# A change to a kernel

A Trainium2 kernel in Tile for eight cores. Each change is traced through the code before it is run; then its result is given, and at the end why.

## The reference

~~~python
import jax, jax.numpy as jnp
from jax import lax
import numpy as np
D_MODEL = 1024
BATCH = 1
SEQ = 2048
DEPTH = 1
CONV_WIDTH = D_MODEL
CONV_KERNEL = 31
HEAD_DIM = 64
N_Q_HEADS = 16
N_KV_HEADS = 4
GROUP = N_Q_HEADS // N_KV_HEADS
ATTN_WIDTH = N_Q_HEADS * HEAD_DIM
KV_WIDTH = N_KV_HEADS * HEAD_DIM
WINDOW = 128
BLOCK = 128
ROPE_THETA = 10000.0
RMS_EPS = 1e-5
LN_EPS = 1e-5
N_BRANCHES = 2
SECTION_WIDTHS = (
    2 * CONV_WIDTH,
    CONV_WIDTH,
    ATTN_WIDTH,
    KV_WIDTH,
    KV_WIDTH,
    ATTN_WIDTH,
    N_BRANCHES * D_MODEL,
)
SPLIT_POINTS = tuple(int(v) for v in np.cumsum(SECTION_WIDTHS)[:-1])
IN_WIDTH = sum(SECTION_WIDTHS)
kernel_name = "hybrid_conformer_conv_swa_sink_gated_block"
def rmsnorm(x, g):
    xf = x.astype(jnp.float32)
    y = xf * lax.rsqrt(jnp.mean(xf * xf, axis=-1, keepdims=True) + RMS_EPS)
    return (y * g.astype(jnp.float32)).astype(x.dtype)
def layernorm(x, g, b):
    xf = x.astype(jnp.float32)
    mu = jnp.mean(xf, axis=-1, keepdims=True)
    var = jnp.mean(jnp.square(xf - mu), axis=-1, keepdims=True)
    y = (xf - mu) * lax.rsqrt(var + LN_EPS)
    return (y * g.astype(jnp.float32) + b.astype(jnp.float32)).astype(x.dtype)
def rope(t, pos):
    inv_freq = ROPE_THETA ** (-jnp.arange(0, HEAD_DIM, 2, dtype=jnp.float32) / HEAD_DIM)
    ang = pos.astype(jnp.float32)[:, None] * inv_freq[None, :]
    cos = jnp.cos(ang)[None, :, None, :]
    sin = jnp.sin(ang)[None, :, None, :]
    tf = t.astype(jnp.float32)
    t1, t2 = jnp.split(tf, 2, axis=-1)
    out = jnp.concatenate([t1 * cos - t2 * sin, t2 * cos + t1 * sin], axis=-1)
    return out.astype(t.dtype)
def conformer_conv(glu_in, w_dw, b_dw, ln_g, ln_b):
    a, b = jnp.split(glu_in, 2, axis=-1)
    h = a * jax.nn.sigmoid(b)
    h = lax.conv_general_dilated(
        h, w_dw[:, None, :].astype(h.dtype), window_strides=(1,),
        padding=[(CONV_KERNEL - 1, 0)],
        dimension_numbers=("NWC", "WIO", "NWC"),
        feature_group_count=CONV_WIDTH) + b_dw
    h = layernorm(h, ln_g, ln_b)
    return jax.nn.silu(h)
def sliding_window_attention(q, k, v, sinks):
    B, S = q.shape[0], q.shape[1]
    nb = S // BLOCK
    qb = q.reshape(B, nb, BLOCK, N_KV_HEADS, GROUP, HEAD_DIM)
    def band(t):
        tb = t.reshape(B, nb, BLOCK, N_KV_HEADS, HEAD_DIM)
        prev = jnp.pad(tb, ((0, 0), (1, 0), (0, 0), (0, 0), (0, 0)))[:, :-1]
        return jnp.concatenate([prev, tb], axis=2)
    kb, vb = band(k), band(v)
    scores = jnp.einsum("bnqhgd,bnkhd->bnhgqk", qb, kb).astype(jnp.float32) * (HEAD_DIM ** -0.5)
    qi = jnp.arange(BLOCK)[:, None]
    kj = jnp.arange(2 * BLOCK)[None, :]
    rel = qi + BLOCK - kj
    in_window = (rel >= 0) & (rel < WINDOW)
    key_pos = jnp.arange(nb)[:, None, None] * BLOCK - BLOCK + kj[None]
    mask = in_window[None] & (key_pos >= 0)
    scores = jnp.where(mask[None, :, None, None], scores, jnp.float32(-1e30))
    sink = sinks.astype(jnp.float32).reshape(N_KV_HEADS, GROUP)[None, None, :, :, None, None]
    m = jnp.maximum(jnp.max(scores, axis=-1, keepdims=True), sink)
    p = jnp.exp(scores - m)
    denom = jnp.sum(p, axis=-1, keepdims=True) + jnp.exp(sink - m)
    probs = (p / denom).astype(v.dtype)
    out = jnp.einsum("bnhgqk,bnkhd->bnqhgd", probs, vb)
    return out.reshape(B, S, ATTN_WIDTH)
def setup_float32(seed: int = 0) -> dict:
    key = jax.random.key(0)
    ks = jax.random.split(key, 13)
    f32 = jnp.float32
    x = jax.random.normal(ks[0], (BATCH, SEQ, D_MODEL), f32)
    norm_g = 1.0 + 0.02 * jax.random.normal(ks[1], (DEPTH, D_MODEL), f32)
    w_in = jax.random.normal(ks[2], (DEPTH, D_MODEL, IN_WIDTH), f32) * D_MODEL ** -0.5
    conv_dw_w = jax.random.normal(ks[3], (DEPTH, CONV_KERNEL, CONV_WIDTH), f32) * CONV_KERNEL ** -0.5
    conv_dw_b = 0.02 * jax.random.normal(ks[4], (DEPTH, CONV_WIDTH), f32)
    conv_ln_g = 1.0 + 0.02 * jax.random.normal(ks[5], (DEPTH, CONV_WIDTH), f32)
    conv_ln_b = 0.02 * jax.random.normal(ks[6], (DEPTH, CONV_WIDTH), f32)
    w_conv_out = jax.random.normal(ks[7], (DEPTH, CONV_WIDTH, D_MODEL), f32) * CONV_WIDTH ** -0.5
    attn_sinks = 0.5 * jax.random.normal(ks[8], (DEPTH, N_Q_HEADS), f32)
    w_attn_out = jax.random.normal(ks[9], (DEPTH, ATTN_WIDTH, D_MODEL), f32) * ATTN_WIDTH ** -0.5
    w_out = jax.random.normal(ks[10], (DEPTH, D_MODEL, D_MODEL), f32) * D_MODEL ** -0.5
    final_norm_g = 1.0 + 0.02 * jax.random.normal(ks[11], (D_MODEL,), f32)
    return {"x": x, "norm_g": norm_g, "w_in": w_in, "conv_dw_w": conv_dw_w,
            "conv_dw_b": conv_dw_b, "conv_ln_g": conv_ln_g, "conv_ln_b": conv_ln_b,
            "w_conv_out": w_conv_out, "attn_sinks": attn_sinks, "w_attn_out": w_attn_out,
            "w_out": w_out, "final_norm_g": final_norm_g}
def reference_float32(x, norm_g, w_in, conv_dw_w, conv_dw_b, conv_ln_g, conv_ln_b,
              w_conv_out, attn_sinks, w_attn_out, w_out, final_norm_g):
    B, S = x.shape[0], x.shape[1]
    pos = jnp.arange(S, dtype=jnp.int32)
    for l in range(DEPTH):
        h = rmsnorm(x, norm_g[l])
        proj = jnp.einsum("bsd,de->bse", h, w_in[l])
        glu_in, conv_gate, q, k, v, attn_gate, merge_logits = jnp.split(proj, SPLIT_POINTS, axis=-1)
        c = conformer_conv(glu_in, conv_dw_w[l], conv_dw_b[l], conv_ln_g[l], conv_ln_b[l])
        y_conv = jnp.einsum("bsc,cd->bsd", c * jax.nn.silu(conv_gate), w_conv_out[l])
        q = rope(q.reshape(B, S, N_Q_HEADS, HEAD_DIM), pos)
        k = rope(k.reshape(B, S, N_KV_HEADS, HEAD_DIM), pos)
        v = v.reshape(B, S, N_KV_HEADS, HEAD_DIM)
        a = sliding_window_attention(q, k, v, attn_sinks[l])
        y_attn = jnp.einsum("bsa,ad->bsd", a * jax.nn.silu(attn_gate), w_attn_out[l])
        gates = jax.nn.sigmoid(merge_logits)
        g_conv, g_attn = jnp.split(gates, 2, axis=-1)
        merged = g_conv * y_conv + g_attn * y_attn
        x = x + jnp.einsum("bsd,de->bse", merged, w_out[l])
    return rmsnorm(x, final_norm_g)
_drawn_inputs = setup_float32
def setup_float32(seed=0):
    import zlib
    import numpy as np
    out = dict(_drawn_inputs(seed))
    spreads = {}
    factors = {'norm_g': 8.0,
     'conv_dw_b': 25.215,
     'conv_ln_g': 108.55,
     'conv_ln_b': 106.38,
     'attn_sinks': 200.0,
     'final_norm_g': 22.616}
    for name, (base, spread) in spreads.items():
        noise = np.random.default_rng([zlib.crc32(name.encode()), seed]).standard_normal(out[name].shape)
        drawn = base * np.exp(spread * noise) if base else spread * noise
        out[name] = __import__('jax').numpy.asarray(drawn.astype(out[name].dtype))
    for name, factor in factors.items():
        out[name] = (out[name] * factor).astype(out[name].dtype)
    return out
def setup_inputs():
    return {k: jnp.asarray(v).astype(jnp.bfloat16) for k, v in setup_float32(0).items()}
def reference(**inputs):
    out = reference_float32(**{k: v.astype(jnp.float32) for k, v in inputs.items()})
    return jax.tree.map(lambda v: v.astype(jnp.bfloat16), out)
~~~

## The kernel

This version passes the check below.

~~~python
import contextlib
import ml_dtypes
import numpy as np
import concourse.bass as bass
import concourse.tile as tile
from concourse import mybir
from concourse.libnrt import PhysicalAddress, logical_to_physical_core_id
from concourse.replica_groups import get_dma_mask_from_physical
BF = mybir.dt.bfloat16
F32 = mybir.dt.float32
U32 = mybir.dt.uint32
ACT = mybir.ActivationFunctionType
ALU = mybir.AluOpType
AX = mybir.AxisListType
P = 128
D = 1024
S = 2048
R = 256
KT = 8
HALO = 128
ROWS = R + HALO
GPAD = 292
HN = 286
C_GATE, C_Q, C_K, C_V, C_AG, C_MC, C_MA = 2048, 3072, 4096, 4352, 4608, 5632, 6656
def input_shard_spec():
    return {}
def _tables():
    pos = np.arange(S, dtype=np.float32)
    inv = (10000.0 ** (-np.arange(0, 64, 2, dtype=np.float32) / 64)).astype(np.float32)
    ang = pos[None, :] * inv[:, None]
    cos = np.tile(np.cos(ang), (4, 1)).astype(np.float32)
    sin = np.tile(np.sin(ang), (4, 1)).astype(np.float32)
    perm = np.zeros((P, P), np.float32)
    for m in range(P):
        if m % 64 < 32:
            perm[m + 32, m] = -1.0
        else:
            perm[m - 32, m] = 1.0
    ident = np.eye(P, dtype=np.float32)
    q = np.arange(P)[:, None]
    j = np.arange(P)[None, :]
    upper = (j > q).astype(np.float32)
    m32 = (np.arange(P)[:, None] % 32 == np.arange(32)[None, :]).astype(np.float32) * 0.5
    consts = np.concatenate([ident, perm, upper.T, m32], axis=1).astype(ml_dtypes.bfloat16)
    sel = np.stack([(np.arange(P)[:, None] % n) == (np.arange(P)[None, :] % n) for n in (64, 32)], axis=1).astype(np.float32) / D
    core = np.zeros((8, P, 2), np.float32)
    core[:7, :, 0] = 1.0
    core[0, :, 1] = -1e30
    return cos, sin, consts, upper, core, sel
def kernel(tc, ins, outs):
    nc = tc.nc
    V, A, G, PE = nc.vector, nc.scalar, nc.gpsimd, nc.tensor
    cos_np, sin_np, consts_np, upper_np, core_np, sel_np = _tables()
    consts_d = nc.inline_tensor(consts_np, name="consts_tab")
    cos_d = nc.inline_tensor(cos_np, name="cos_tab")
    sin_d = nc.inline_tensor(sin_np, name="sin_tab")
    upper_d = nc.inline_tensor(upper_np.astype(np.uint32), name="upper_tab")
    sel_d = nc.inline_tensor(sel_np, name="sel_tab")
    core_d = nc.inline_tensor(core_np, name="core_tab")
    x_d = ins["x"].rearrange("b s d -> (b s) d")
    w_in = ins["w_in"].rearrange("o (kt p) e -> p (o kt) e", p=P)
    out_d = outs[0].rearrange("b s d -> (b s) d")
    ET = mybir.EngineType
    with contextlib.ExitStack() as es:
        cpool = es.enter_context(tc.tile_pool(name="const", bufs=1))
        apool = es.enter_context(tc.tile_pool(name="act", bufs=1))
        tpool = es.enter_context(tc.tile_pool(name="tmp", bufs=2))
        wpool = es.enter_context(tc.tile_pool(name="w", bufs=7))
        ps = es.enter_context(tc.tile_pool(name="ps", bufs=4, space=bass.MemoryType.PSUM))
        ps2 = es.enter_context(tc.tile_pool(name="ps2", bufs=3, space=bass.MemoryType.PSUM))
        ps3 = es.enter_context(tc.tile_pool(name="ps3", bufs=1, space=bass.MemoryType.PSUM))
        dpool = es.enter_context(tc.tile_pool(name="dram", bufs=1, space=bass.MemoryType.DRAM))
        def psum(shape, dt=F32):
            return ps.tile(shape, dt, name="mm", tag="mm")
        def psum2(shape, dt=F32):
            return ps2.tile(shape, dt, name="at", tag="at")
        def psum3(shape, dt=F32):
            return ps3.tile(shape, dt, name="tp", tag="tp")
        def ftmp(n=R, dt=F32):
            return tpool.tile([P, n], dt, name="f", tag="f", bufs=6)
        order = ["b0", "a0", "b1", "a1", "kv", "q0", "q1", "g0", "mc0", "g1", "mc1", "c0", "ma0", "c1", "ma1",
                 "wa0", "wa1", "wc0", "wc1", "wo0", "wo1"]
        w_src = {"b0": 1024, "b1": 1536, "a0": 0, "a1": 512, "kv": C_K, "q0": C_Q, "q1": C_Q + 512, "g0": C_AG, "g1": C_AG + 512,
                 "c0": C_GATE, "c1": C_GATE + 512, "mc0": C_MC, "mc1": C_MC + 512, "ma0": C_MA, "ma1": C_MA + 512}
        w_out3 = {"wa": "w_attn_out", "wc": "w_conv_out", "wo": "w_out"}
        chunks = {}
        def load(nm, parts=1):
            t = wpool.tile([P, KT, 512], BF, name="wch", tag="wch")
            if nm in w_src:
                src = w_in[:, :, w_src[nm]:w_src[nm] + 512]
            else:
                src = ins[w_out3[nm[:2]]].rearrange("o (t p) e -> p (o t) e", p=P)[:, :, int(nm[2]) * 512:int(nm[2]) * 512 + 512]
            n = 512 // parts
            chunks[nm] = t
            return [lambda q=nc.sync, i=i: q.dma_start(out=t[:, :, i * n:(i + 1) * n], in_=src[:, :, i * n:(i + 1) * n])
                    for i in range(parts)]
        def load_next():
            for nm in order:
                if nm not in chunks:
                    load(nm)[0]()
                    return
        hT = apool.tile([P, KT, R], BF, name="hT")
        hg = apool.tile([P, KT, R + 4], BF, name="hg", tag="hg")
        hgt = apool.tile([P, KT, 32], BF, name="hgt")
        hgd = dpool.tile([D, GPAD], BF, name="hgd")
        kr = apool.tile([P, 2, ROWS], BF, name="kr")
        vt = apool.tile([P, 3, 256], BF, name="vt")
        def proj(out, nm, o, r0, n):
            w = chunks[nm]
            for k in range(KT):
                PE.matmul(out, lhsT=w[:, k, o:o + P], rhs=hT[:, k, r0:r0 + n], start=(k == 0), stop=(k == KT - 1))
        def glu_evac(i, pb, pa):
            tb = ftmp()
            A.activation(out=tb[:], in_=pb[:], func=ACT.Tanh, scale=0.5)
            V.scalar_tensor_tensor(out=hg[:, i, 0:R], in0=tb[:], scalar=1.0, in1=pa[:], op0=ALU.add, op1=ALU.mult)
        with tc.manual_schedule(engines={ET.PE, ET.SP, ET.DVE, ET.Activation, ET.Pool}):
            warm = cpool.tile([P, 512], BF, name="warm")
            V.memset(warm[:], 0.0)
            eps = cpool.tile([P, 1], F32, name="eps")
            V.memset(eps[:], 1e-5)
            wps = psum2([P, 512])
            def warmup(n):
                for _ in range(n):
                    PE.matmul(wps[:], lhsT=warm[:, 0:P], rhs=warm[:], start=True, stop=True)
            lb, la = load("b0", 2), load("a0", 2)
            cb = cpool.tile([P, 3 * P + 32], BF, name="cb")
            nc.scalar.dma_start(out=cb[:], in_=consts_d[:, :])
            ident, perm, upT, m32 = cb[:, 0:P], cb[:, P:2 * P], cb[:, 2 * P:3 * P], cb[:, 3 * P:]
            ngrow = cpool.tile([8, P], BF, name="ngrow")
            nc.scalar.dma_start(out=ngrow[:], in_=ins["norm_g"].rearrange("o (t p) -> (o t) p", p=P))
            dum = cpool.tile([P, 1], F32, name="dum")
            A.activation(out=dum[:], in_=eps[:], func=ACT.Sqrt)
            wt = apool.tile([P, D], BF, name="wt", tag="wt")
            V.memset(wt[:], 0.0)
            vrow = cpool.tile([24, P], BF, name="vrow")
            for i, nm in enumerate(["conv_dw_b", "conv_ln_g", "conv_ln_b"]):
                G.dma_start(out=vrow[8 * i:8 * i + 8, :], in_=ins[nm].rearrange("o (t p) -> (o t) p", p=P))
            dw = ins["conv_dw_w"].rearrange("o k c -> (o k) c")
            for s in range(4):
                n = 8 if s < 3 else 7
                G.dma_start(out=wt[32 * s:32 * s + n, :], in_=dw[s:s + 4 * (n - 1) + 1:4, :])
            G.memset(hg[:, :, R:R + 4], 0.0)
            halo = contextlib.ExitStack()
            hx = halo.enter_context(tc.collective(replica_groups=[list(range(8))], shared_outs=[hgd[:], kr[:], vt[:]],
                                                  sems=4, alternate_barrier_sems=True))
            pid = nc.sync.partition_id()
            own = pid * R
            xt = apool.tile([P, 2, D], BF, name="xt", tag="xt")
            core_t = cpool.tile([P, 2], F32, name="core_t")
            nc.sync.dma_start(out=xt[:, 0, :], in_=x_d[bass.ds(own, P), :])
            lb[0]()
            nc.sync.dma_start(out=xt[:, 1, :], in_=x_d[bass.ds(own + P, P), :])
            la[0]()
            nc.sync.dma_start(out=core_t[:], in_=core_d[bass.ds(pid, 1), :, :].rearrange("o p c -> p (o c)"))
            lb[1]()
            la[1]()
            for _ in range(3):
                load_next()
            ropet = cpool.tile([P, 2, R], F32, name="ropet")
            nc.sync.dma_start(out=ropet[:, 0, :], in_=cos_d[:, bass.ds(own, R)])
            nc.sync.dma_start(out=ropet[:, 1, :], in_=sin_d[:, bass.ds(own, R)])
            up_u = cpool.tile([P, P], U32, name="up_u")
            nc.sync.dma_start(out=up_u[:], in_=upper_d[:, :])
            skb = cpool.tile([P, 16], BF, name="skb")
            nc.sync.dma_start(out=skb[:], in_=ins["attn_sinks"].broadcast_to([P, 16]))
            load_next()
            xr = apool.tile([P, 3 * 512 + 2 * 256], BF, name="xr")
            fg = cpool.tile([P, 512 + 256], BF, name="fg")
            sel = cpool.tile([P, 2, P], F32, name="sel")
            ones = cpool.tile([P, P], BF, name="ones")
            V.memset(ones[:], 1.0 / 1024)
            warmup(13)
            gv = cpool.tile([P, 4, KT], F32, name="gv")
            ng, bdw, lng, lnb = gv[:, 0, :], gv[:, 1, :], gv[:, 2, :], gv[:, 3, :]
            vps = psum3([P, 8], BF)
            PE.transpose(vps[:], ngrow[:], ident[0:8, 0:8])
            ss = cpool.tile([P, 2], F32, name="ss")
            xns = {}
            def norm_a(j):
                junk = tpool.tile([P, D], BF, name="junk", tag="junk", bufs=1)
                A.activation(out=junk[:], in_=xt[:, j, :], func=ACT.Square, accum_out=ss[:, j:j + 1])
                sq = tpool.tile([P, 1], F32, name="sq", tag="sq")
                A.activation(out=sq[:], in_=ss[:, j:j + 1], func=ACT.Sqrt, scale=1.0 / D, bias=eps[:, 0:1])
                rs = tpool.tile([P, 1], F32, name="rs", tag="rs")
                V.reciprocal(out=rs[:], in_=sq[:])
                xn = tpool.tile([P, D], BF, name="xn", tag="xn")
                for hf in range(2):
                    cs = slice(hf * 512, hf * 512 + 512)
                    V.tensor_scalar(out=xn[:, cs], in0=xt[:, j, cs], scalar1=rs[:, 0:1], scalar2=None, op0=ALU.mult)
                xns[j] = xn
            def norm_b(j):
                tp = psum2([P, KT, P], BF)
                for k in range(KT):
                    PE.transpose(tp[:, k, :], xns[j][:, k * P:(k + 1) * P], ident)
                for hf in range(2):
                    ks = slice(hf * 4, hf * 4 + 4)
                    V.tensor_tensor(out=hT[:, ks, j * P:(j + 1) * P], in0=tp[:, ks, :],
                                    in1=ng[:, ks].unsqueeze(2).broadcast_to([P, 4, P]), op=ALU.mult)
            tiles = [(psum([P, R]), psum([P, R])) for _ in range(2)]
            def first(ab, i, r0, n):
                proj(tiles[i][ab][:, r0:r0 + n], ("b0", "a0")[ab], i * P, r0, n)
            def first2(ab, r0, n):
                w = chunks[("b0", "a0")[ab]]
                for k in range(KT):
                    for i in range(2):
                        PE.matmul(tiles[i][ab][:, r0:r0 + n], lhsT=w[:, k, i * P:i * P + P], rhs=hT[:, k, r0:r0 + n],
                                  start=(k == 0), stop=(k == KT - 1))
            norm_a(0)
            V.tensor_copy(out=ng, in_=vps[:])
            norm_b(0)
            norm_a(1)
            first2(0, 0, P)
            norm_b(1)
            first2(1, 0, P)
            first2(0, P, P)
            first(1, 0, P, P)
            first(1, 1, P, P)
            for i in range(2):
                glu_evac(i, *tiles[i])
            vps2 = psum3([P, 24], BF)
            PE.transpose(vps2[:], vrow[:], ident[0:24, 0:24])
            V.tensor_copy(out=gv[:, 1:4, :].rearrange("p a b -> p (a b)"), in_=vps2[:])
            wsh = apool.tile([P, 32, 32], BF, name="wsh", tag="wsh")
            V.transpose(out=wsh[:].rearrange("p g t -> p (g t)"), in_=wt[:])
            wc = apool.tile([P, 32, 8, 32], BF, name="wc", tag="wcb")
            def wc_part(eng, q):
                eng.tensor_tensor(out=wc[:, q * 4:q * 4 + 4],
                                  in0=wsh[:, q * 4:q * 4 + 4, 0:8].unsqueeze(3).broadcast_to([P, 4, 8, 32]),
                                  in1=m32.unsqueeze(1).unsqueeze(1).broadcast_to([P, 4, 8, 32]), op=ALU.mult)
            for q in range(6):
                wc_part(G, q)
        ms = es.enter_context(contextlib.ExitStack())
        ms.enter_context(tc.manual_schedule(engines={ET.PE, ET.SP}))
        hsh = apool.tile([P, 32, HN], BF, name="hsh", tag="hsh")
        def shift_wr(i0, n):
            nc.sync.dma_start(out=hgd[i0 * P:(i0 + n) * P, 32:GPAD].rearrange("(t p) c -> p t c", p=P), in_=hg[:, i0:i0 + n, :])
            V.tensor_scalar(out=hgt[:, i0:i0 + n, :], in0=hg[:, i0:i0 + n, R - 32:R], scalar1=core_t[:, 0:1], scalar2=None, op0=ALU.mult)
        def shift_rd(i0, n):
            for s in range(4):
                nc.sync.dma_start(out=hsh[32 * s:32 * s + 32, i0 * 4:(i0 + n) * 4, :],
                                  in_=hgd[i0 * P:(i0 + n) * P, s:s + HN].rearrange("(g c) t -> c g t", c=32))
        for i in range(2, 8):
            pb = psum([P, R])
            proj(pb[:], f"b{i // 4}", i % 4 * P, 0, R)
            pa = psum([P, R])
            proj(pa[:], f"a{i // 4}", i % 4 * P, 0, R)
            glu_evac(i, pb, pa)
            if i == 2:
                wc_part(V, 6)
            if i == 4:
                wc_part(V, 7)
            if i == 3:
                shift_wr(0, 4)
                load_next()
            if i == 7:
                shift_wr(4, 4)
        def exchange(q0, sends):
            incs = set()
            for arm in tc.SwitchCoreId([ET.Pool]):
                rank = arm.logical % 8
                base = arm.logical - rank
                phys = [logical_to_physical_core_id(base + r, arm.node_id_4, trn_type="TRN2") for r in range(8)]
                dst = PhysicalAddress.from_phys(phys[(rank + 1) % 8])
                mask = 0xffff
                for r in range(8):
                    mask &= get_dma_mask_from_physical(phys[r], phys[(r + 1) % 8])
                incs.add(bin(mask).count("1"))
                for q, pairs in enumerate(sends, q0):
                    hx.remote_dma_fused([bass.RemoteDMATransfer(
                        dma_engine_mask=mask, pieces=[
                            ([bass.Src(i_)], [bass.Dst(o_, rid=dst.rid, pnc=dst.pnc, write_sem=hx.sems[q].sem)])
                            for o_, i_ in pairs])])
            (n,) = incs
            for q, pairs in enumerate(sends, q0):
                hx.wait_inc(hx.sems[q], n, acquire=[o_ for o_, _ in pairs], expected_ns=6000 if q0 else None)
        exchange(0, [[(hgd[i * P:(i + 1) * P, 0:32], hgt[:, i, :]) for i in range(h, h + 4)] for h in (0, 4)])
        shift_rd(0, 4)
        shift_rd(4, 4)
        qr = apool.tile([P, 8, R], BF, name="qr", tag="wsh")
        kd = apool.tile([P, 2, ROWS], BF, name="kd", tag="wt")
        vd = apool.tile([P, 2, 256], BF, name="vd")
        def rope_a(pq, n):
            qb = tpool.tile([P, n], BF, name="qb", tag="qb")
            A.activation(out=qb[:], in_=pq, func=ACT.Copy)
            return qb
        def rope_b(dst, pq, qb, eng):
            n = R
            pr = psum2([P, n])
            PE.matmul(pr[:], lhsT=perm, rhs=qb[:], start=True, stop=True)
            t1, t2 = ftmp(n), ftmp(n)
            V.tensor_tensor(out=t1[:], in0=pq, in1=ropet[:, 0, :], op=ALU.mult)
            V.tensor_tensor(out=t2[:], in0=pr[:], in1=ropet[:, 1, :], op=ALU.mult)
            eng.tensor_tensor(out=dst, in0=t1[:], in1=t2[:], op=ALU.add)
        pend = []
        def flush():
            while pend:
                rope_b(*pend.pop(0))
        for kk in range(2):
            pk = psum([P, R])
            proj(pk[:], "kv", kk * P, 0, R)
            flush()
            pend.append((kr[:, kk, HALO:ROWS], pk[:], rope_a(pk[:], R), V))
        for j in range(2):
            pv = psum([P, 256])
            for k in range(KT):
                PE.matmul(pv[:], lhsT=hT[:, k, j * P:(j + 1) * P], rhs=chunks["kv"][:, k, 256:512], start=(k == 0), stop=(k == KT - 1))
            flush()
            A.activation(out=vt[:, j + 1, :], in_=pv[:], func=ACT.Copy, scale=2.0)
        exchange(2, [[(kr[:, kk, 0:HALO], kr[:, kk, R:ROWS]) for kk in range(2)], [(vt[:, 0, :], vt[:, 2, :])]])
        halo.close()
        for _ in range(5):
            load_next()
        for hh in range(8):
            pq = psum([P, R])
            proj(pq[:], f"q{hh // 4}", hh % 4 * P, 0, R)
            flush()
            pend.append((qr[:, hh, :], pq[:], rope_a(pq[:], R), G))
            if hh % 4 == 3:
                load_next()
        for kk in range(2):
            A.activation(out=kd[64:128, kk, :], in_=kr[0:64, kk, :], func=ACT.Copy)
            V.tensor_copy(out=kd[0:64, kk, :], in_=kr[64:128, kk, :])
        G.tensor_tensor(out=vd[:], in0=vt[:, 0:2, :], in1=vt[:, 1:3, :], op=ALU.subtract)
        sk = cpool.tile([P, 16], F32, name="sk")
        V.tensor_copy(out=sk[:].rearrange("p (g h t) -> p g h t", g=4, h=2), in_=skb[:].rearrange("p (g t h) -> p g h t", g=4, h=2))
        nsk = cpool.tile([P, 16], F32, name="nsk")
        V.tensor_scalar(out=nsk[:], in0=sk[:], scalar1=-1.0, scalar2=None, op0=ALU.mult)
        hgb = cpool.tile([P, 2, KT], F32, name="hgb")
        V.tensor_scalar(out=hgb[:], in0=gv[:, 2:4, :], scalar1=0.5, scalar2=None, op0=ALU.mult)
        sgc = apool.tile([P, KT, R], BF, name="sgc")
        sga = apool.tile([P, KT, R], BF, name="sga")
        oT = apool.tile([P, KT, R], BF, name="oT")
        def gate(dst, nm, i):
            pg = psum([P, R])
            proj(pg[:], f"{nm}{i // 4}", i % 4 * P, 0, R)
            flush()
            tg_ = ftmp()
            A.activation(out=tg_[:], in_=pg[:], func=ACT.Tanh, scale=0.5)
            V.scalar_tensor_tensor(out=dst, in0=tg_[:], scalar=1.0, in1=pg[:], op0=ALU.add, op1=ALU.mult)
            if i % 4 == 3:
                load_next()
        for r_, n, nq, xo_, fo in ((0, 64, 1, 0, 0), (P, 64, 2, 512, None), (64, 32, 2, 1536, 512)):
            w = n * 8
            for j in range(P // n):
                nc.sync.dma_start(out=xr[n * j:n * j + n, xo_:xo_ + nq * w].rearrange("r (q c) -> r q c", c=w),
                                  in_=x_d[bass.ds(own + r_, nq * n), j * w:j * w + w].rearrange("(q r) c -> r q c", r=n))
                if fo is not None:
                    nc.sync.dma_start(out=fg[n * j:n * j + n, fo:fo + w],
                                      in_=ins["final_norm_g"].rearrange("(o d) -> o d", o=1)[:, j * w:j * w + w].broadcast_to([n, w]))
        nc.sync.dma_start(out=sel[:], in_=sel_d[:, :, :])
        def hi(off, fn, *args):
            with tc.high_priority(offset=off):
                return fn(*args)
        def attn_a(rt, g):
            sts = [psum2([P, 2, 256]), psum2([P, 2, 256])]
            for t in range(2):
                for half in range(2):
                    lo = 64 * half
                    PE.matmul(sts[half][:, t, :], lhsT=qr[lo:lo + 64, 2 * g + t, rt * P:(rt + 1) * P],
                              rhs=(kr if g % 2 == half else kd)[lo:lo + 64, g // 2, rt * P:rt * P + 256], start=True, stop=True,
                              skip_group_check=True)
            mx = tpool.tile([P, 4], F32, name="mx", tag="mx")
            for half in range(2):
                st = sts[half]
                if rt == 0:
                    V.tensor_scalar(out=st[:, :, 0:P], in0=st[:, :, 0:P], scalar1=core_t[:, 1:2], scalar2=None, op0=ALU.add)
                V.copy_predicated(out=st[:, :, P:256], mask=up_u[:].unsqueeze(1).broadcast_to([P, 2, P]), data=st[:, :, 0:P])
                V.tensor_reduce(out=mx[:, half * 2:half * 2 + 2], in_=st[:, :, P:256], axis=AX.X, op=ALU.max)
            nb = tpool.tile([P, 4], F32, name="nb", tag="nb")
            V.scalar_tensor_tensor(out=nb[:], in0=mx[:], scalar=-0.125, in1=nsk[:, g * 4:g * 4 + 4], op0=ALU.mult, op1=ALU.min)
            esk = tpool.tile([P, 4], F32, name="esk", tag="esk")
            V.tensor_tensor(out=esk[:], in0=sk[:, g * 4:g * 4 + 4], in1=nb[:], op=ALU.add)
            pb = tpool.tile([P, 4, P], BF, name="pb", tag="pb")
            dn = tpool.tile([P, 4], F32, name="dn", tag="dn")
            for half in range(2):
                for t in range(2):
                    c = half * 2 + t
                    A.activation(out=pb[:, c, :], in_=sts[half][:, t, P:256], func=ACT.Exp, scale=0.125,
                                 bias=nb[:, c:c + 1], accum_out=dn[:, c:c + 1])
            A.activation(out=esk[:], in_=esk[:], func=ACT.Exp)
            V.tensor_tensor(out=dn[:], in0=dn[:], in1=esk[:], op=ALU.add)
            V.reciprocal(out=dn[:], in_=dn[:])
            pn = tpool.tile([P, 4, P], BF, name="pn", tag="pn")
            for c in range(4):
                V.tensor_scalar(out=pn[:, c, :], in0=pb[:, c, :], scalar1=dn[:, c:c + 1], scalar2=None, op0=ALU.mult)
            return pn
        def attn_b(pn):
            tp = psum3([P, 4, P], BF)
            for h in range(4):
                PE.transpose(tp[:, h, :], pn[:, h, :], ident)
            pp = tpool.tile([P, 4, P], BF, name="pp", tag="pp")
            pc = tpool.tile([P, 4, P], BF, name="pc", tag="pc")
            V.tensor_tensor(out=pp[:], in0=tp[:], in1=upT.unsqueeze(1).broadcast_to([P, 4, P]), op=ALU.mult)
            A.activation(out=pc[:], in_=tp[:], func=ACT.Copy)
            return pp, pc
        def attn_c(rt, g, pp, pc):
            po = psum3([P, 2, P])
            for half in range(2):
                lo = half * 64
                PE.matmul(po[lo:lo + 64, :, :], lhsT=vd[:, rt, g * 64:g * 64 + 64], rhs=pp[:, 2 * half:2 * half + 2, :], start=True, stop=False)
            for half in range(2):
                lo = half * 64
                PE.matmul(po[lo:lo + 64, :, :], lhsT=vt[:, rt + 1, g * 64:g * 64 + 64], rhs=pc[:, 2 * half:2 * half + 2, :], start=False, stop=True)
            V.tensor_tensor(out=oT[:, g * 2:g * 2 + 2, rt * P:(rt + 1) * P], in0=po[:],
                            in1=sga[:, g * 2:g * 2 + 2, rt * P:(rt + 1) * P], op=ALU.mult)
        cv = apool.tile([P, KT, R], BF, name="cv", tag="xt")
        cq = apool.tile([P, KT, R], BF, name="cq", tag="cq")
        mg = apool.tile([P, 2, KT, R], BF, name="mg")
        cT = apool.tile([P, KT, R], BF, name="cT", tag="hg")
        mu = cpool.tile([P, R], F32, name="mu")
        var = cpool.tile([P, R], F32, name="var")
        def conv(i):
            pc = psum([P, R])
            for tg in range(8):
                for j in range(4):
                    g = 4 * i + j
                    PE.matmul(pc[32 * j:32 * j + 32, :], lhsT=wc[:, g, tg, :],
                              rhs=hsh[:, g, 2 + 4 * tg:2 + 4 * tg + R], start=(tg == 0), stop=(tg == 7))
            A.activation(out=cv[:, i, :], in_=pc[:], func=ACT.Identity, bias=bdw[:, i:i + 1])
            G.tensor_tensor(out=cq[:, i, :], in0=cv[:, i, :], in1=cv[:, i, :], op=ALU.mult)
        def stats():
            pm = psum([P, R])
            for i in range(KT):
                PE.matmul(pm[:], lhsT=ones[:], rhs=cv[:, i, :], start=(i == 0), stop=(i == KT - 1))
            pe2 = psum([P, R])
            for i in range(KT):
                PE.matmul(pe2[:], lhsT=ones[:], rhs=cq[:, i, :], start=(i == 0), stop=(i == KT - 1))
            A.activation(out=mu[:], in_=pm[:], func=ACT.Copy)
            V.tensor_tensor(out=var[:], in0=mu[:], in1=mu[:], op=ALU.mult)
            V.tensor_tensor(out=var[:], in0=pe2[:], in1=var[:], op=ALU.subtract)
            V.tensor_scalar(out=var[:], in0=var[:], scalar1=0.0, scalar2=1e-5, op0=ALU.max, op1=ALU.add)
            A.activation(out=var[:], in_=var[:], func=ACT.Ln)
            A.activation(out=var[:], in_=var[:], func=ACT.Exp, scale=-0.5)
        big = apool.tile([P, KT, R], F32, name="big")
        lnc = apool.tile([P, KT, R], F32, name="lnc", tag="lnc")
        def ln_a(i):
            G.tensor_tensor(out=big[:, i, :], in0=cv[:, i, :], in1=mu[:], op=ALU.subtract)
            G.tensor_tensor(out=big[:, i, :], in0=big[:, i, :], in1=var[:], op=ALU.mult)
            G.tensor_scalar(out=lnc[:, i, :], in0=big[:, i, :], scalar1=lng[:, i:i + 1], scalar2=lnb[:, i:i + 1], op0=ALU.mult, op1=ALU.add)
        def ln_b(i):
            e = big[:, i, :]
            th = ftmp()
            A.activation(out=th[:], in_=e, func=ACT.Tanh, scale=hgb[:, 0, i:i + 1], bias=hgb[:, 1, i:i + 1])
            u = tpool.tile([P, R], BF, name="u", tag="u")
            V.scalar_tensor_tensor(out=u[:], in0=th[:], scalar=1.0, in1=lnc[:, i, :], op0=ALU.add, op1=ALU.mult)
            V.tensor_tensor(out=cT[:, i, :], in0=u[:], in1=sgc[:, i, :], op=ALU.mult)
        def mgate(b, i):
            pg = psum([P, R])
            proj(pg[:], f"{('mc', 'ma')[b]}{i // 4}", i % 4 * P, 0, R)
            A.activation(out=mg[:, b, i, :], in_=pg[:], func=ACT.Tanh, scale=0.5)
            if i % 4 == 3:
                load_next()
        fillers = []
        for i in range(8):
            fillers += [lambda i=i: gate(sga[:, i, :], "g", i), lambda i=i: mgate(0, i)]
        for i in range(8):
            fillers += [lambda i=i: (gate(sgc[:, i, :], "c", i), ln_b(i)), lambda i=i: mgate(1, i)]
        fillers += [lambda i=i: (y_attn(i, slice(P, R)), y_attn(i + 1, slice(P, R))) for i in (0, 2, 4, 6)]
        def fill(n):
            for _ in range(n):
                if fillers:
                    fillers.pop(0)()
        mT = apool.tile([P, KT, R], BF, name="mT", tag="cq")
        y2 = apool.tile([P, KT, R], F32, name="y2", tag="lnc")
        def y_attn(i, rs_):
            o = (i % 4) * P
            n = rs_.stop - rs_.start
            pz = (psum, psum2)[i % 2 if n == 64 else 0]([P, n])
            for k in range(KT):
                PE.matmul(pz[:], lhsT=chunks[f"wa{i // 4}"][:, k, o:o + P], rhs=oT[:, k, rs_], start=(k == 0), stop=(k == KT - 1))
            V.scalar_tensor_tensor(out=y2[:, i, rs_], in0=mg[:, 1, i, rs_], scalar=1.0, in1=pz[:], op0=ALU.add, op1=ALU.mult)
        def y_conv(i, rs_):
            o = (i % 4) * P
            n = rs_.stop - rs_.start
            py = (psum, psum2)[i % 2]([P, n])
            for k in range(KT):
                PE.matmul(py[:], lhsT=chunks[f"wc{i // 4}"][:, k, o:o + P], rhs=cT[:, k, rs_], start=(k == 0), stop=(k == KT - 1))
            y1 = ftmp(n)
            V.scalar_tensor_tensor(out=y1[:], in0=mg[:, 0, i, rs_], scalar=1.0, in1=py[:], op0=ALU.add, op1=ALU.mult)
            V.tensor_tensor(out=mT[:, i, rs_], in0=y1[:], in1=y2[:, i, rs_], op=ALU.add)
        for i in range(8):
            conv(i)
            flush()
            if i == 3:
                A.activation(out=dum[:], in_=cv[:, 3, 0:1], func=ACT.Ln, scale=0.0, bias=1.0)
        steps = [(rt, g) for rt in (1, 0) for g in range(4)]
        pns, pvs = {}, {}
        for n in range(10):
            if n < 8:
                pns[n] = hi(400, attn_a, *steps[n])
            if n == 0:
                fill(1)
                hi(1000, stats)
                for i in range(KT):
                    ln_a(i)
                fill(2)
                continue
            fill(1)
            if n >= 2:
                hi(800, attn_c, *steps[n - 2], *pvs[n - 2])
            fill(2 if n < 9 else 0)
            if n < 9:
                pvs[n - 1] = hi(800, attn_b, pns[n - 1])
                fill(1)
        fill(len(fillers))
        recvs = [apool.tile([P, 8, D], BF, name="recv0", tag="hsh"), apool.tile([P, 8, D], BF, name="recv1", tag="wcb")]
        pieces = [(128, 64, 512, 0), (192, 64, 1024, 0), (0, 64, 0, 0), (64, 32, 1536, 512), (96, 32, 1792, 512)]
        mines = []
        def final_a(q):
            r0, n, xo_, fo = pieces[q]
            nt, w = P // n, n * 8
            po = psum([P, w])
            for k in range(KT):
                for j in range(nt):
                    c0 = j * w
                    PE.matmul(po[n * j:n * j + n, :], lhsT=mT[:, k, r0:r0 + n],
                              rhs=chunks[f"wo{c0 // 512}"][:, k, c0 % 512:c0 % 512 + w], start=(k == 0), stop=(k == KT - 1))
            xo = tpool.tile([P, w], F32, name="xo", tag="xo")
            nh = w // 256
            s2 = tpool.tile([P, 2], F32, name="s2", tag="s2")
            for c in range(nh):
                cs = slice(c * 256, c * 256 + 256)
                V.scalar_tensor_tensor(out=xo[:, cs], in0=po[:, cs], scalar=0.125, in1=xr[:, xo_ + c * 256:xo_ + c * 256 + 256],
                                       op0=ALU.mult, op1=ALU.add)
                jk = tpool.tile([P, 256], BF, name="jk", tag="jk")
                A.activation(out=jk[:], in_=xo[:, cs], func=ACT.Square, accum_out=s2[:, c:c + 1])
            if nh == 2:
                V.tensor_tensor(out=s2[:, 0:1], in0=s2[:, 0:1], in1=s2[:, 1:2], op=ALU.add)
            return xo, s2
        def final_b(q, xo, s2):
            r0, n, xo_, fo = pieces[q]
            w = n * 8
            pt = psum3([P, 1])
            PE.matmul(pt[:], lhsT=sel[:, 0 if n == 64 else 1, :], rhs=s2[:, 0:1], start=True, stop=True)
            rs = tpool.tile([P, 1], F32, name="rsf", tag="rsf")
            A.activation(out=rs[:], in_=pt[:], func=ACT.Sqrt, bias=eps[:, 0:1])
            V.reciprocal(out=rs[:], in_=rs[:])
            mine = apool.tile([P, w], BF, name=f"mine{q}")
            V.scalar_tensor_tensor(out=mine[:], in0=xo[:], scalar=rs[:, 0:1], in1=fg[:, fo:fo + w], op0=ALU.mult, op1=ALU.mult)
            mines.append(mine)
        def own_out(q, eng):
            r0, n, _, _ = pieces[q]
            w = n * 8
            for j in range(P // n):
                eng.dma_start(out=out_d[r0:r0 + n, j * w:j * w + w], in_=mines[q][n * j:n * j + n, :])
        pend2 = []
        def settle():
            while pend2:
                final_b(*pend2.pop(0))
        for q in range(4):
            rs_ = slice((q * 64 + P) % R, (q * 64 + P) % R + 64)
            for i in range(KT):
                if q >= 2:
                    y_attn(i, rs_)
                if q >= 2 and i == 5:
                    settle()
            for i in range(KT):
                y_conv(i, rs_)
                if i == 5:
                    settle()
            settle()
            pend2.append((q,) + final_a(q))
            if q == 3:
                pend2.append((4,) + final_a(4))
            if q:
                own_out(q - 1, A)
        settle()
        ms.close()
        es.enter_context(tc.manual_schedule(engines={ET.PE, ET.SP, ET.Activation, ET.Pool}))
        np_ = len(pieces)
        def slot(q, lo, hi_):
            r0, n, _, _ = pieces[q]
            return recvs[r0 // P][r0 % P:r0 % P + n, lo:hi_, :]
        with tc.collective(replica_groups=[list(range(8))], shared_outs=[r[:] for r in recvs], sems=np_, alternate_barrier_sems=True) as cc:
            for arm in tc.SwitchCoreId([ET.Pool]):
                rank = arm.logical % 8
                base = arm.logical - rank
                phys = [logical_to_physical_core_id(base + r, arm.node_id_4, trn_type="TRN2") for r in range(8)]
                dst = PhysicalAddress.from_phys(phys[0])
                masks = [get_dma_mask_from_physical(phys[r], phys[0]) for r in range(8)]
                if rank == 0:
                    cc.wait_entry_barrier(synchronizes=[recvs[0][:]])
                    n = sum(bin(m).count("1") for m in masks[1:])
                    for q in range(np_):
                        cc.wait_inc(cc.sems[q], n * P // pieces[q][1], acquire=[slot(q, 0, 8)])
                else:
                    for q in range(np_):
                        r0, n, _, _ = pieces[q]
                        w = n * 8
                        for j in range(P // n):
                            cc.remote_dma(recvs[r0 // P][r0 % P:r0 % P + n, rank, j * w:j * w + w], mines[q][n * j:n * j + n, :],
                                          remote_sem=cc.sems[q], pid=dst.pnc, routing_id=dst.rid, dma_engine_mask=masks[rank])
        own_out(3, A)
        own_out(4, G)
        with tc.If(pid == 0):
            for q, (r0, n, _, _) in enumerate(pieces):
                nc.sync.dma_start(out=out_d.rearrange("(k r) d -> r k d", k=8)[r0:r0 + n, 1:8, :], in_=slot(q, 1, 8))
~~~

## The check

Each version is built for the chip and then run in the instruction-level simulator with its race detector on. The run must end, and the outputs must be finite and agree with the reference within bounds. A version can fail by a data race, a semaphore race, a deadlock, NaN or inf, wrong values, a read of memory that it has not written, or a refusal by the build. The simulator fills memory that was never written with NaN and refuses most reads of bytes that still belong to an earlier tile. Tile gives a tile its slot at its first write; tiles of one tag take their slots in the order in which the code first writes them, while other ready work may be reordered; a deadlock over slots is found when the kernel is built. The race detector takes semaphore waits and drains, with what follows from them, as order. Queue order serves between TensorE's matmuls and transposes, except in the row-tile case below; on another engine it does not order a compute instruction's write after an earlier compute instruction's read, whatever the distance. It also counts as data races, when nothing orders them, two engines on one PSUM bank and 32-partition quadrant, reads included; two matmuls from different row tiles of one tiling mode into one bank and quadrant; and two Pool instructions in which different Q7 cores both read or both write the same 16 partitions, the cores being counted from each operand's start partition. A wait on an engine's compute instruction covers its earlier compute instructions. Most reads of SBUF or PSUM bytes last written under another tensor's name are refused, padding included.

## Change 1, to the kernel above

~~~diff
--- before.py
+++ after.py
@@ -321,6 +321,9 @@
             A.activation(out=kd[64:128, kk, :], in_=kr[0:64, kk, :], func=ACT.Copy)
             V.tensor_copy(out=kd[0:64, kk, :], in_=kr[64:128, kk, :])
         G.tensor_tensor(out=vd[:], in0=vt[:, 0:2, :], in1=vt[:, 1:3, :], op=ALU.subtract)
+        cbias = cpool.tile([1, 3 * P], BF, name="cbias")
+        V.memset(cbias[:], 1.0)
+        V.tensor_scalar(out=cbias[:, P:3 * P], in0=cbias[:, P:3 * P], scalar1=core_t[0:1, 1:2], scalar2=None, op0=ALU.mult)
         sk = cpool.tile([P, 16], F32, name="sk")
         V.tensor_copy(out=sk[:].rearrange("p (g h t) -> p g h t", g=4, h=2), in_=skb[:].rearrange("p (g t h) -> p g h t", g=4, h=2))
         nsk = cpool.tile([P, 16], F32, name="nsk")
@@ -357,13 +360,15 @@
                 for half in range(2):
                     lo = 64 * half
                     PE.matmul(sts[half][:, t, :], lhsT=qr[lo:lo + 64, 2 * g + t, rt * P:(rt + 1) * P],
-                              rhs=(kr if g % 2 == half else kd)[lo:lo + 64, g // 2, rt * P:rt * P + 256], start=True, stop=True,
+                              rhs=(kr if g % 2 == half else kd)[lo:lo + 64, g // 2, rt * P:rt * P + 256], start=True, stop=(rt == 1),
+                              skip_group_check=True)
+            if rt == 0:
+                for half in range(2):
+                    PE.matmul(sts[half][:, :, 0:P], lhsT=cbias[:, 0:P], rhs=cbias[:, P:3 * P], start=False, stop=True,
                               skip_group_check=True)
             mx = tpool.tile([P, 4], F32, name="mx", tag="mx")
             for half in range(2):
                 st = sts[half]
-                if rt == 0:
-                    V.tensor_scalar(out=st[:, :, 0:P], in0=st[:, :, 0:P], scalar1=core_t[:, 1:2], scalar2=None, op0=ALU.add)
                 V.copy_predicated(out=st[:, :, P:256], mask=up_u[:].unsqueeze(1).broadcast_to([P, 2, P]), data=st[:, :, 0:P])
                 V.tensor_reduce(out=mx[:, half * 2:half * 2 + 2], in_=st[:, :, P:256], axis=AX.X, op=ALU.max)
             nb = tpool.tile([P, 4], F32, name="nb", tag="nb")
@@ -419,12 +424,10 @@
             A.activation(out=cv[:, i, :], in_=pc[:], func=ACT.Identity, bias=bdw[:, i:i + 1])
             G.tensor_tensor(out=cq[:, i, :], in0=cv[:, i, :], in1=cv[:, i, :], op=ALU.mult)
         def stats():
-            pm = psum([P, R])
-            for i in range(KT):
-                PE.matmul(pm[:], lhsT=ones[:], rhs=cv[:, i, :], start=(i == 0), stop=(i == KT - 1))
-            pe2 = psum([P, R])
-            for i in range(KT):
-                PE.matmul(pe2[:], lhsT=ones[:], rhs=cq[:, i, :], start=(i == 0), stop=(i == KT - 1))
+            pm, pe2 = psum([P, R]), psum([P, R])
+            for dst, src, ks in ((pe2, cq, range(7)), (pm, cv, range(8)), (pe2, cq, (7,))):
+                for i in ks:
+                    PE.matmul(dst[:], lhsT=ones[:], rhs=src[:, i, :], start=(i == 0), stop=(i == KT - 1))
             A.activation(out=mu[:], in_=pm[:], func=ACT.Copy)
             V.tensor_tensor(out=var[:], in0=mu[:], in1=mu[:], op=ALU.mult)
             V.tensor_tensor(out=var[:], in0=pe2[:], in1=var[:], op=ALU.subtract)
@@ -483,17 +486,16 @@
             flush()
             if i == 3:
                 A.activation(out=dum[:], in_=cv[:, 3, 0:1], func=ACT.Ln, scale=0.0, bias=1.0)
+        hi(1000, stats)
         steps = [(rt, g) for rt in (1, 0) for g in range(4)]
         pns, pvs = {}, {}
         for n in range(10):
             if n < 8:
                 pns[n] = hi(400, attn_a, *steps[n])
             if n == 0:
-                fill(1)
-                hi(1000, stats)
                 for i in range(KT):
                     ln_a(i)
-                fill(2)
+                fill(3)
                 continue
             fill(1)
             if n >= 2:
~~~

### Trace

1. The diff, in order.
 - Hunk 1: new tile `cbias` [1, 384] bf16 in `cpool`; a V memset to 1.0, then V scales columns 128:384 by `core_t[0:1, 1:2]`.
 - Hunk 2: in `attn_a`, score matmuls get `stop=(rt == 1)`. For rt 0, a K=1 matmul with `start=False` adds the core-0 mask into `sts[half][:, :, 0:P]`. The V `tensor_scalar` add on PSUM goes. Tag "at" is concerned.
 - Hunk 3: `stats` issues pe2 over cq 0..6, then pm over cv 0..7, then pe2 over cq 7. Tag "mm".
 - Hunk 4: `hi(1000, stats)` moves ahead of the attention loop; `fill(1)` and `fill(2)` become `fill(3)`.

2. `cbias`: who writes its bytes? `V.memset(cbias[:], 1.0)` covers all 384 columns of partition 0, and the `tensor_scalar` then rewrites 128:384 in place. `core_t` was filled from `core_d[pid]`, whose column 1 is -1e30 on core 0 and 0 elsewhere. So columns 0:128 are 1.0 and columns 128:384 are -1e30 or 0, finite in bf16. Both operands start at partition 0, and the pointer scalar is one partition of fp32. The read after write on V and the later PE reads are tracked by Tile on this tile's accesses. The growth is 768 bytes per partition. Nothing fails here.

3. Shapes of the mask matmul: `lhsT=cbias[:, 0:P]` is [1, 128], K=1, M=128. `rhs=cbias[:, P:3 * P]` is [1, 256]. The output `sts[half][:, :, 0:P]` is [128, 2, 128], 256 fp32 columns in two runs of 128, inside one 2 KiB bank, since `[P, 2, 256]` fp32 is exactly 2048 bytes per partition. The element counts agree. The output pattern has one dimension more than rhs; no printed line shows whether the builder minds, so the verdict does not rest on it.

4. Can the K=1 matmul collide with a score matmul of another row tile? Scores use rows 0:64 for half 0 and 64:128 for half 1; both t of one half go into one bank from the same row tile. The mask matmul has its single row at partition 0, in a 32-row strip. For half 1 it follows a row tile at 64 in the 64-row tiling. The detector's rule names two row tiles of one tiling mode, and these are two modes, so that clause does not name the pair. A small doubt remains.

5. What do the written-bits hold when the mask matmul starts? Take rt=0, half=0, with the bank laid out as t=0 in columns 0..255 and t=1 in columns 256..511.
 - First trip, t=0: `start=True` clears the bits of the whole bank over four quadrants, writes columns 0..255 and sets their bits.
 - Next, t=1 on the same bank: also `start=True`. The Trainium skill (PSUM) says a first matmul clears bits over the whole 2 KiB bank on the quadrants it writes, whichever bytes it writes, and leaves data alone. M is 128, so all four quadrants are covered. The bits of columns 0..255 become clear, their data stays, and columns 256..511 are set.
 - The half=1 matmuls between them go to the other bank and change nothing here.
 - The mask matmul with `start=False` names columns 0..127 (t=0) and 256..383 (t=1). Columns 256..383 have their bits set, so the bias is added. Columns 0..127 have clear bits, so they are overwritten with the bias alone.
 The half=1 bank goes the same way. `skip_group_check=True` silences the group check and does not restore a bit.

6. What does the overwrite cost? On core 0 the overwritten value is -1e30, which is the masked value anyway, so core 0 survives. On cores 1..7 the bias is 0, so for t=0 the 128 scores against the previous block become exactly 0. Then `V.copy_predicated(out=st[:, :, P:256], ...)` copies these zeros where j > q, and the max, the Exp and the row sum all use them. The hit covers rows 0..127 of each of cores 1..7, all four groups g (steps 4 to 7), heads with t=0: 8 of 16 heads. Rows with rt=1 have no mask matmul and stay correct; there the missing bit is never consulted.

7. Does it show in the output, or do sinks drown it? `norm_g` scaled by 8 gives q and k entries near 8, so scores after the 0.125 scale have a spread near 64, and the softmax is almost one-hot. Sinks have a spread near 100, while the maximum over 128 keys is near 160, so most heads choose a real key. When the right key lies in the previous block, about half the time over the rows, a zero score picks another row of v. The attention branch is roughly 45 against roughly 430 for the convolution branch, so affected rows move by about 7 percent of their scale. That is far above bf16 rounding, and finite, since every exponent is bounded by its own row maximum.

8. `stats`: pe2 and pm are two tiles of tag "mm", each a bank of its own. pe2 starts at i=0, is left open over cq 0..6 while pm runs 0..7 in another bank, and closes with cq 7. A first matmul in pm's bank clears nothing in pe2's. The `start` flag is true only at i=0 of each source, so `(7,)` accumulates. No fault.

9. Can the earlier `stats` stall PE for ever? PE is in program order there: conv 0..7, then stats. It waits on `cv` from A and `cq` from G. G's `cq` needs `cv` only, and `cv` needs conv's own bank. The `mu` and `var` writes need the finished sums, and `ln_a` still comes after them in the code. Four "mm" buffers hold pm and pe2 plus conv banks, which A frees. No cycle. `fill(3)` runs the same fillers in the same order.

10. The removed V add leaves `copy_predicated` as the first V access of the bank. It now waits for the mask matmul, which overlaps its `data` columns, so no unordered pair of engines arises on that bank.

11. Forecast: the certain fault is step 5, present on every schedule because PE runs in program order: the t=1 start clears the t=0 bits and the mask matmul replaces scores instead of adding. Doubts over the operand rank (step 3) and the row tiles (step 4) are only possible and weaker. Finite, wrong outputs on cores 1..7 are expected.

Verdict before the run: it gives wrong values (chance of passing: 5 in 100).

### Result

The version gave wrong values.

~~~text
AssertionError: relative error 4.462944e-02 > 2e-2
assert 0.044629435246809804 < 0.02
~~~

## Trying a fix

Step 5 found it: the relative error 4.462944e-02, above 2e-2, fits its overwritten t=0 scores. A repair can run each mask matmul while its scores' bits are set, directly after that t's score matmul, before the next `start=True`. The other printed groups are sound.

~~~diff
--- before.py
+++ after.py
@@ -363,8 +363,7 @@
                               rhs=(kr if g % 2 == half else kd)[lo:lo + 64, g // 2, rt * P:rt * P + 256], start=True, stop=(rt == 1),
                               skip_group_check=True)
-            if rt == 0:
-                for half in range(2):
-                    PE.matmul(sts[half][:, :, 0:P], lhsT=cbias[:, 0:P], rhs=cbias[:, P:3 * P], start=False, stop=True,
-                              skip_group_check=True)
+                    if rt == 0:
+                        PE.matmul(sts[half][:, t, 0:P], lhsT=cbias[:, 0:P], rhs=cbias[:, P:2 * P], start=False, stop=True,
+                                  skip_group_check=True)
             mx = tpool.tile([P, 4], F32, name="mx", tag="mx")
             for half in range(2):
~~~

Each mask matmul now finds the bits of its 128 columns set by the score matmul before it, so it adds. The later start for t=1 clears bits but leaves the finished t=0 data. No space is added; rt 0 has four mask matmuls of 128 columns instead of two of 256. The one-row matmul still shares a bank with half 1's row tile, a doubt. It weighs little. Chance of passing: 88 in 100.

The patched version passed the check.

The pass confirms that the zeroed t=0 scores were the fault, and the patch cures it: each mask matmul adds while its bits are set, and the mask stays on TensorE. It gives up one mask matmul per half for two of 128 columns, and leaves `cbias` columns 256:384 written but unread. `start=(t == 0)` on the score matmuls was another place to mend. The patched version was not run on a chip.

## Why change 1 failed

The rule is the PSUM page's of the Trainium skill: a first matmul clears the written-bits of its whole bank on the quadrants it writes, and one without the flag overwrites where the bit is clear. Before the change VectorE added the mask, and its reads and writes of PSUM do not depend on the bits. A chip would be harmed: the page measured this overwrite on trn2, without any error raised.

The trace in hindsight. The forecast was right. Step 5 decided it: two whole-bank starts, then one accumulate across both. Several numbers in step 7 are estimates with no printed derivation, among them "about 7 percent of their scale" and the two branch sizes; the error that the check reports, 4.5 percent, is not limited to the affected rows. The wrong-values result shows that the build accepted the operand rank left open in step 3. The patched version keeps K=1 mask matmuls beside row tile 64 and passed with the race detector on, which settles the doubt of step 4 for the check. That says nothing about the chip.

To carry over. When a mask or bias is moved into a PSUM accumulation, check for every column it names that no later `start=True` into the same bank and quadrant came between that column's own matmul and the accumulating one.
